# A change to a kernel

A Trainium2 kernel in Tile for eight cores. Each change is traced through the code before it is run; then its result is given, and at the end why.

## The inputs

From the reference program:

~~~python
D_MODEL = 1024
BATCH = 1
SEQ = 1024
DEPTH = 1
D_MIX = D_MODEL
D_HGRN = D_MIX // 2
D_CONV = D_MIX - D_HGRN
HGRN_HEAD_DIM = 128
HGRN_HEADS = D_HGRN // HGRN_HEAD_DIM
CHUNK = 64
CONV_WIDTH = 31
CONV_PAD = CONV_WIDTH // 2
N_IN = 5 * D_HGRN + 2 * D_CONV
PEER_HEADS = 8
PEER_KEYS = 128
PEER_EXPERTS = PEER_KEYS * PEER_KEYS
PEER_TOPK = 16
PEER_DKEY = 256
PEER_HALF = PEER_DKEY // 2
PEER_BLOCK = 128
EPS = 1e-6
kernel_name = 'hgrn2_conformer_peer_hybrid_encoder'
_drawn_inputs = setup_float32
def setup_float32(seed: int = 0) -> dict:
    key = jax.random.key(0)
    ks = jax.random.split(key, 24)
    nrm = jax.random.normal
    f32 = jnp.float32
    Dm = D_MODEL
    return {
        'x': nrm(ks[0], (BATCH, SEQ, Dm), f32),
        'c': nrm(ks[1], (BATCH, Dm), f32),
        'ada_w': nrm(ks[2], (DEPTH, Dm, 6 * Dm), f32) * (0.5 * Dm ** -0.5),
        'ada_b': nrm(ks[3], (DEPTH, 6 * Dm), f32) * 0.02,
        'norm_mix_g': 1.0 + 0.05 * nrm(ks[4], (DEPTH, Dm), f32),
        'w_in': nrm(ks[5], (DEPTH, Dm, N_IN), f32) * Dm ** -0.5,
        'lb_gamma_fwd': 0.1 * nrm(ks[6], (DEPTH + 1, D_HGRN), f32),
        'lb_gamma_bwd': 0.1 * nrm(ks[7], (DEPTH + 1, D_HGRN), f32),
        'hgrn_norm_g': 1.0 + 0.05 * nrm(ks[8], (DEPTH, D_HGRN), f32),
        'conv_w': nrm(ks[9], (DEPTH, CONV_WIDTH, D_CONV), f32) * CONV_WIDTH ** -0.5,
        'conv_b': 0.02 * nrm(ks[10], (DEPTH, D_CONV), f32),
        'conv_ln_g': 1.0 + 0.05 * nrm(ks[11], (DEPTH, D_CONV), f32),
        'conv_ln_b': 0.02 * nrm(ks[12], (DEPTH, D_CONV), f32),
        'w_out': nrm(ks[13], (DEPTH, D_MIX, Dm), f32) * D_MIX ** -0.5,
        'norm_ffn_g': 1.0 + 0.05 * nrm(ks[14], (DEPTH, Dm), f32),
        'peer_wq': nrm(ks[15], (DEPTH, Dm, PEER_HEADS * PEER_DKEY), f32) * Dm ** -0.5,
        'peer_keys1': nrm(ks[16], (DEPTH, PEER_KEYS, PEER_HALF), f32) * PEER_HALF ** -0.5,
        'peer_keys2': nrm(ks[17], (DEPTH, PEER_KEYS, PEER_HALF), f32) * PEER_HALF ** -0.5,
        'peer_u': nrm(ks[18], (DEPTH, PEER_EXPERTS, Dm), f32) * Dm ** -0.5,
        'peer_v': nrm(ks[19], (DEPTH, PEER_EXPERTS, Dm), f32),
        'final_ada_w': nrm(ks[20], (Dm, 2 * Dm), f32) * (0.5 * Dm ** -0.5),
        'final_ada_b': 0.02 * nrm(ks[21], (2 * Dm,), f32),
        'final_norm_g': 1.0 + 0.05 * nrm(ks[22], (Dm,), f32),
    }
def setup_float32(seed=0):
    import zlib
    import numpy as np
    out = dict(_drawn_inputs(seed))
    spreads = {}
    factors = {'norm_mix_g': 2.798,
     'lb_gamma_fwd': 8.0,
     'lb_gamma_bwd': 8.0,
     'hgrn_norm_g': 3.813,
     'conv_b': 16.163,
     'conv_ln_g': 11.946,
     'conv_ln_b': 29.683,
     'norm_ffn_g': 3.073}
    for name, (base, spread) in spreads.items():
        noise = np.random.default_rng([zlib.crc32(name.encode()), seed]).standard_normal(out[name].shape)
        drawn = base * np.exp(spread * noise) if base else spread * noise
        out[name] = __import__('jax').numpy.asarray(drawn.astype(out[name].dtype))
    for name, factor in factors.items():
        out[name] = (out[name] * factor).astype(out[name].dtype)
    return out
def setup_inputs():
    return {k: jnp.asarray(v).astype(jnp.bfloat16) for k, v in setup_float32(0).items()}
~~~

## The kernel

This version passes the check below. Parts that the changes do not touch are left out, as marked.

~~~python
import numpy as np
import ml_dtypes
import concourse.bass as bass
import concourse.tile as tile
from concourse import mybir
from concourse.kernels.custom_comms.mesh import tile_mesh_einops_device
F32 = mybir.dt.float32
BF = mybir.dt.bfloat16
I32 = mybir.dt.int32
ALU = mybir.AluOpType
ACT = mybir.ActivationFunctionType
AX = mybir.AxisListType
ALL = ("core_a", "core_b", "hbm")
RG = [list(range(8))]
D = 1024
EPS = 1e-6
SCALE = 120000.0
BASEQ = 512.0
def input_shard_spec():
    return {
        "peer_u": (None, ALL, None),
        "peer_v": (None, ALL, None),
        "ada_w": (None, None, ALL),
        "ada_b": (None, ALL),
        "final_ada_w": (None, ALL),
        "final_ada_b": (ALL,),
    }
def kernel(tc, ins, outs):
# ... lines 29 to 50 left out
    fin_d = nc.inline_tensor(fin_np.astype(ml_dtypes.bfloat16), "fin_c")
# ... lines 52 to 62 left out
    with es:
        persist = es.enter_context(tc.sbuf_pool(name="persist", bufs=1))
        psA = es.enter_context(tc.psum_pool(name="psA", bufs=1))
        psT = es.enter_context(tc.psum_pool(name="psT", bufs=2))
        def pa(name):
            return psA.tile([128, 512], F32, tag="a", name=name, bufs=4)
        def pt(name):
            return psT.tile([128, 1024], BF, tag="t", name=name)
        def pf2(name):
            return psA.tile([128, 2048], BF, tag="f", name=name, bufs=1)
        POOL, PE, DVE, SCA = (mybir.EngineType.Pool, mybir.EngineType.PE, mybir.EngineType.DVE, mybir.EngineType.Activation)
        ident = persist.tile([128, 128], BF, name="ident")
        flags = persist.tile([128, 4], F32, name="flags")
        cmask = persist.tile([128, 128], I32, name="cmask")
        ones = persist.tile([128, 128], BF, name="ones")
        nc.vector.memset(ones[:], 1.0)
        epsb = persist.tile([128, 1], F32, name="epsb")
        nc.vector.memset(epsb[:], EPS)
        mhalf = persist.tile([128, 8], F32, name="mhalf")
        nc.vector.memset(mhalf[:], -0.5)
        uT = persist.tile([128, 16, 8, 128], BF, name="uT")
        h2f = persist.tile([128, 1024], F32, name="h2f")
        h2r = persist.tile([128, 8, 128], F32, name="h2r")
        g2bc = persist.tile([128, 1024], BF, name="g2bc")
        hn2T = [persist.tile([128, 4, 128], BF, name=f"hn2T{a}") for a in range(2)]
        iotai = persist.tile([128, 128], I32, name="iotai")
        keysT = persist.tile([128, 2, 128], BF, name="keysT")
# ... lines 90 to 93 left out
        def rsqrt(dst, src):
            n, w = src.shape
            nc.gpsimd.tensor_scalar(dst, src, EPS, None, ALU.add)
            nc.gpsimd.tensor_tensor(dst, dst, mhalf[0:n, 0:w], ALU.pow)
        def rsqrt_dve(dst, src):
            n, w = src.shape
            v, y, u = [fp.tile([128, 8], F32, name="nt", tag=f"nt{j}")[0:n, 0:w] for j in range(3)]
            nc.vector.tensor_scalar(v, src, EPS, None, ALU.add)
            nc.vector.tensor_scalar(u.bitcast(I32), v.bitcast(I32), 1, None, ALU.logical_shift_right)
            nc.vector.tensor_scalar(y.bitcast(I32), u.bitcast(I32), -1.0, float(0x5f3759df), ALU.mult, ALU.add)
            for it in range(3):
                nc.vector.tensor_mul(u, y, y)
                nc.vector.tensor_mul(u, u, v)
                nc.vector.tensor_scalar(u, u, -0.5, 1.5, ALU.mult, ALU.add)
                nc.vector.tensor_mul(dst if it == 2 else y, y, u)
        def rsqrt_act(dst, src):
            n = src.shape[0]
            nc.scalar.activation(dst, src, ACT.Ln, bias=epsb[0:n])
            nc.scalar.activation(dst, dst, ACT.Exp, scale=-0.5)
        smask = fp.tile([128, 512], BF, name="smask")
# ... lines 114 to 116 left out
        two = fp.tile([128, 128], BF, name="two")
# ... lines 118 to 120 left out
        vecc = fp.tile([8, 128], BF, name="vecc")
        veca = fp.tile([8, 128], BF, name="veca")
        vecb = fp.tile([12, 128], BF, name="vecb")
        vec2 = fp.tile([32, 128], BF, name="vec2")
        def vload(eng, tl, row, ap, n):
            eng.dma_start(out=tl[row:row + n, :], in_=ap.rearrange("(k p) -> k p", p=128))
        perm = fp.tile([128, 128], BF, name="perm")
        nc.sync.dma_start(out=perm[:], in_=perm_d[bass.ds(dirn, 1), :, :].rearrange("a p f -> (a p) f"))
        adaw = persist.tile([128, 8, 768], BF, name="adaw", tag="w16", bufs=3)
        fadaw = fp.tile([128, 8, 256], BF, name="fadaw", tag="h3")
        xs = persist.tile([128, 8, 1024], BF, name="xs", tag="w16", bufs=3)
# ... lines 132 to 136 left out
        pay = fp.tile([128, 8], F32, name="pay")
# ... lines 138 to 142 left out
        gath = persist.tile([128, 8, 8], F32, name="gath")
# ... lines 144 to 149 left out
        cw = fp.tile([124, 128], BF, name="cw")
# ... lines 151 to 155 left out
        kuT = fp.tile([128, 16, 128], BF, name="kuT")
        nc.gpsimd.memset(kuT[:], 0.0)
        sT = fp.tile([128, 8, 128], BF, name="sT", tag="r1")
# ... lines 159 to 161 left out
        def warm(n, rhs):
            wt = pa("warm")
            for _ in range(n):
                nc.tensor.matmul(wt[:], lhsT=ones[:], rhs=rhs, start=True, stop=True)
        colc = fp.tile([128, 8], F32, name="colc")
        tp = pf2("tpv")
        nc.tensor.transpose(tp[:, 0:8], vecc[:], ident[0:8, 0:8])
        nc.vector.tensor_copy(colc[:], tp[:, 0:8])
        csig = fp.tile([128, 8], F32, name="csig")
        nc.scalar.activation(csig[:], colc[:], ACT.Sigmoid)
        cact = fp.tile([128, 8], BF, name="cact")
        nc.vector.tensor_mul(cact[:], csig[:], colc[:])
        cola = fp.tile([128, 8], F32, name="cola")
        ps = pa("mv")
# ... lines 176 to 183 left out
        tp = pf2("tpa")
# ... lines 185 to 191 left out
        modC = persist.tile([128, 64], F32, name="modC")
        xT = persist.tile([128, 8, 8, 128], BF, name="xT", tag="w16", bufs=3)
        junk = fp.tile([128, 1024], BF, name="junk", tag="e4")
        junk2 = fp.tile([128, 1024], BF, name="junk2", tag="r5")
        ssx = [fp.tile([128, 2], F32, name=f"ssx{j}") for j in range(4)]
        rsx = [fp.tile([128, 2], F32, name=f"rsx{j}") for j in range(4)]
        def square(i):
            acc = ssx[i // 2][:, i % 2:i % 2 + 1]
            if i in (2, 3):
                nc.vector.tensor_tensor_reduce(junk2[:], xs[:, i, :], xs[:, i, :], 1.0 / D, 0.0, ALU.mult, ALU.add, acc)
            else:
                nc.scalar.activation(junk[:], xs[:, i, :], ACT.Square, scale=1.0 / 32, accum_out=acc)
        def xscale(i):
            for b in range(2):
                nc.vector.tensor_scalar(xs[:, i + b, :], xs[:, i + b, :], rsx[i // 2][:, b:b + 1], None, ALU.mult)
        def xtr(i):
            tp = pt("tpx")
            for k in range(8):
                nc.tensor.transpose(tp[:, k * 128:(k + 1) * 128], xs[:, i, k * 128:(k + 1) * 128], perm[:])
            return tp
        def xevac(i, tp, eng):
            eng(xT[:, i, :, :], tp[:].rearrange("p (k t) -> p k t", k=8))
        dgs = []
        for j in range(2):
            dg = persist.tile([128, 2, 31, 128], BF, name=f"dgm{j}", tag="w16", bufs=3)
            dgs.append(dg)
        def build_dg(m, a, b):
            W, n = slice(a, b), b - a
            nc.gpsimd.affine_select(out=dgs[m // 2][:, m % 2, W, :],
                                    in_=cwv[:, m, W].unsqueeze(2).broadcast_to([128, n, 128]),
                                    pattern=[[0, n], [-1, 128]], compare_op=ALU.is_equal, fill=0.0, base=0,
                                    channel_multiplier=1)
        square(0)
        wh = fp.tile([128, 3, 8, 128], BF, name="wh", tag="wh")
        xo = fp.tile([128, 1024], BF, name="xo")
        xh = fp.tile([32, 1024], BF, name="xh", tag="e3")
# ... lines 228 to 239 left out
        keys = fp.tile([128, 2, 128], BF, name="keys")
# ... lines 241 to 247 left out
        cwT = fp.tile([128, 124], BF, name="cwT")
        tp = pf2("tpc")
        nc.tensor.transpose(tp[:, 0:124], cw[:], ident[0:124, 0:124])
        warm(4, smask[:])
        col = fp.tile([128, 12], F32, name="col")
# ... lines 253 to 265 left out
        A1 = fp.tile([128, 8], F32, name="A1")
        nc.vector.scalar_tensor_tensor(A1[:], modC[:, 8:16], 1.0, col[:, 0:8], ALU.add, ALU.mult)
        wgc = persist.tile([128, 8, 1536], BF, name="wgc", tag="wgc")
# ... lines 269 to 274 left out
        un0 = persist.tile([128, 4, 1024], BF, name="un0", tag="ws")
# ... lines 276 to 278 left out
        B1b = fp.tile([128, 8], BF, name="B1b")
# ... lines 280 to 288 left out
        lbd = fp.tile([128, 4], F32, name="lbd")
        lb = fp.tile([128, 1], F32, name="lb")
        omlb = fp.tile([128, 1], F32, name="omlb")
        nomlb = fp.tile([128, 1], F32, name="nomlb")
# ... lines 293 to 303 left out
        wz = fp.tile([128, 8, 128], BF, name="wz", tag="bba")
        wqs = fp.tile([128, 8, 128], BF, name="wqs", tag="bbb")
# ... lines 306 to 310 left out
        def zproj(hf):
            ps = pzs[hf] = pa("pz")
            for k in range(8):
                nc.tensor.matmul(ps[:], lhsT=wz[:, k, :], rhs=xT[:, hf * 4:hf * 4 + 4, k, :], start=(k == 0), stop=(k == 7))
# ... lines 315 to 320 left out
        wv = fp.tile([128, 8, 128], BF, name="wv", tag="c1")
        bz = fp.tile([128, 4], F32, name="bz")
        ps = pa("pb1")
# ... lines 324 to 328 left out
        sso = fp.tile([128, 4], F32, name="sso")
        nc.gpsimd.memset(sso[:], 1.0)
        hoT = fp.tile([128, 8, 160], BF, name="hoT")
        ab = fp.tile([128, 2, 8, 2], F32, name="ab")
# ... lines 333 to 337 left out
        HS = [slice(0, 512), slice(512, 1024)]
        g1bc = fp.tile([128, 1024], BF, name="g1bc")
        g1d = fp.tile([128, 8, 128], BF, name="g1d", tag="abc")
        g1p = []
        def spread(hf):
            ps = pa("pbc")
            for kk in range(4):
                nc.tensor.matmul(ps[:, kk * 128:(kk + 1) * 128], lhsT=ones[:], rhs=g1d[:, hf * 4 + kk, :], start=True, stop=True)
            g1p.append(ps)
        def sso_squares():
            nc.scalar.activation(junk[:], xo[:], ACT.Square, scale=1.0 / 32, accum_out=sso[:, 0:1])
            nc.scalar.activation(junk[0:32, :], xh[:], ACT.Square, scale=1.0 / 32, accum_out=sso[0:32, 1:2])
            rsqrt(sso[:, 2:4], sso[:, 0:2])
        sg = fp.tile([128, 1024], F32, name="sg", tag="h1")
        qz = fp.tile([128, 1024], F32, name="qz", tag="h3")
        kf = fp.tile([128, 1024], BF, name="kf", tag="r5")
        logf = fp.tile([128, 1024], F32, name="logf", tag="h2")
        for hf in range(2):
# ... lines 356 to 366 left out
        for hf in range(2):
# ... lines 368 to 371 left out
        bvt = fp.tile([128, 128], BF, name="bvt")
        ps = pa("pb2")
# ... lines 374 to 378 left out
        xnm = fp.tile([128, 1024], BF, name="xnm", tag="bba")
        xnh = fp.tile([32, 1024], BF, name="xnh", tag="r2")
        nc.vector.tensor_scalar(xnm[:], xo[:], sso[:, 2:3], None, ALU.mult)
        nc.vector.tensor_scalar(xnh[:], xh[:], sso[0:32, 3:4], None, ALU.mult)
        vv = fp.tile([128, 8, 128], BF, name="vv", tag="r4")
        def values(hf):
            ps = pa("pv")
            for i in range(4):
                o = ps[:, i * 128:(i + 1) * 128]
                for k in range(8):
                    nc.tensor.matmul(o, lhsT=xT[:, hf * 4 + i, k, :], rhs=wv[:, k, :], start=(k == 0), stop=False)
                nc.tensor.matmul(o, lhsT=two[:], rhs=bvt[:], start=False, stop=True)
            return ps
        def vcopy(hf, ps):
            nc.scalar.copy(vv[:, hf * 4:(hf + 1) * 4, :], ps[:].rearrange("p (i t) -> p i t", i=4))
        bb = fp.tile([128, 1024], F32, name="bb", tag="bb2")
        def scan_b(hf):
            nc.vector.tensor_tensor_scan(bb[:, HS[hf]], smask[:], logf[:, HS[hf]], 0.0, ALU.mult, ALU.add)
        def queries_mm(hf):
            ps = pa("pq")
            for k in range(8):
                nc.tensor.matmul(ps[:], lhsT=wqs[:, k, :], rhs=xT[:, hf * 4:hf * 4 + 4, k, :], start=(k == 0), stop=(k == 7))
            return ps
        qh = fp.tile([128, 1024], F32, name="qh")
        def queries_act(hf, ps):
            nc.scalar.activation(qz[:, HS[hf]], ps[:], ACT.Tanh, scale=0.5, bias=bz[:, 2:3])
            nc.scalar.activation(qh[:, HS[hf]], ps[:], ACT.Identity, scale=0.5, bias=bz[:, 2:3])
        def queries_mul(hf):
            nc.vector.scalar_tensor_tensor(qf[:, HS[hf]], qz[:, HS[hf]], 1.0, qh[:, HS[hf]], ALU.add, ALU.mult)
        abc = fp.tile([128, 128, 8], F32, name="abc", tag="abc")
        zz = fp.tile([128, 3, 16, 64], BF, name="zz", tag="wh")
        b3 = bb[:].rearrange("p (n c) -> p n c", c=64)
        bm = fp.tile([128, 16, 64], F32, name="bm", tag="h2")
        bl = fp.tile([128, 16, 64], F32, name="bl", tag="h1")
        e1 = fp.tile([128, 1024], BF, name="e1", tag="e1")
        e2 = fp.tile([128, 1024], BF, name="e2", tag="e2")
        e3 = fp.tile([128, 1024], BF, name="e3", tag="e3")
        e4 = fp.tile([128, 1024], BF, name="e4", tag="e4")
# ... lines 417 to 419 left out
        an = [fp.tile([128, 8], F32, name=f"an{j}") for j in range(2)]
# ... lines 421 to 424 left out
        def mk_bl(hf, eng):
            eng.tensor_tensor(bl[:, N8[hf], :], b3[:, N8[hf], 63:64].broadcast_to([128, 8, 64]), b3[:, N8[hf], :], ALU.subtract)
        def mk_bm(hf, eng):
            eng.tensor_tensor(bm[:, N8[hf], :], b3[:, N8[hf], :], b3[:, N8[hf], 31:32].broadcast_to([128, 8, 64]), ALU.subtract)
        def exp_state(hf):
            nc.scalar.activation(e4[:, HS[hf]], blf[:, HS[hf]], ACT.Exp)
            nc.scalar.activation(an[hf][:], b3[:, N8[hf], 63], ACT.Exp)
        def exp_1(hf):
            nc.scalar.activation(e1[:, HS[hf]], bmf[:, HS[hf]], ACT.Exp)
        def exp_2(hf):
            nc.scalar.activation(e2[:, HS[hf]], bmf[:, HS[hf]], ACT.Exp, scale=-1.0)
        def exp_3(hf):
            nc.scalar.activation(e3[:, HS[hf]], bb[:, HS[hf]], ACT.Exp)
        def mk_ku(hf):
            nc.vector.tensor_mul(ku[:, HS[hf]], kf[:, HS[hf]], e4[:, HS[hf]])
        def tr_ku(hf):
            tp = pt("tku")
            for i in range(4):
                nc.tensor.transpose(tp[:, i * 128:(i + 1) * 128], ku[:, hf * 512 + i * 128:hf * 512 + (i + 1) * 128], ident[:])
            return tp
        def cp_ku(hf, tp):
            for par in range(2):
                P = slice(64 * par, 64 * par + 64)
                nc.scalar.copy(kuT[P, hf * 8 + par:hf * 8 + 8:2, :], tp[P, 0:512].rearrange("p (i t) -> p i t", i=4))
        def mk_abc(hf):
            nc.gpsimd.tensor_copy(abc[:, :, 1:8], an[hf][:, 1:8].unsqueeze(1).broadcast_to([128, 128, 7]))
        def updates(hf):
            pu = psA.tile([128, 128, 8], F32, name="pu", tag="f", bufs=1)
            for j in range(8):
                n = hf * 8 + j
                for b in range(2):
                    V = slice(64 * b, 64 * b + 64)
                    nc.tensor.matmul(pu[:, V, j], lhsT=kuT[:, n, :], rhs=vv[:, n // 2, V], start=True, stop=True)
            return pu
        def scan_s(hf, pu):
            if hf == 1:
                nc.vector.scalar_tensor_tensor(pu[:, :, 0], Sb0[:].rearrange("p (d n) -> p d n", n=8)[:, :, 7], an[1][:, 0:1],
                                               pu[:, :, 0], ALU.mult, ALU.add)
            nc.vector.tensor_tensor_scan((Sb0, Sb1)[hf][:], abc[:].rearrange("p d n -> p (d n)"),
                                         pu[:].rearrange("p d n -> p (d n)"), 0.0, ALU.mult, ALU.add)
        def mk_rel(hf):
            H, N = HS[hf], N8[hf]
            nc.vector.tensor_mul(qr[:, H], qf[:, H], e1[:, H])
            nc.vector.tensor_mul(zz[:, 0, N, 0:32], kf3[:, N, 0:32], e23[:, N, 0:32])
            nc.vector.tensor_mul(zz[:, 1, N, 32:64], kf3[:, N, 32:64], e23[:, N, 32:64])
            nc.vector.tensor_copy(zz[:, 2, N, 32:64], qr3[:, N, 32:64])
        def mk_qe(hf):
            nc.vector.tensor_mul(qe[:, HS[hf]], qf[:, HS[hf]], e3[:, HS[hf]])
        def scores_mm(hf):
            ps = pa("psc")
            for i in range(4):
                t = hf * 4 + i
                kr1, kr2, qr2 = [zz[:, j, 2 * t:2 * t + 2, :].rearrange("p n c -> p (n c)") for j in range(3)]
                nc.tensor.matmul(ps[:, i * 128:(i + 1) * 128], lhsT=kr1,
                                 rhs=qr[:, t * 128:(t + 1) * 128], start=True, stop=False)
                nc.tensor.matmul(ps[:, i * 128:(i + 1) * 128], lhsT=kr2, rhs=qr2, start=False, stop=True)
            return ps
        def scores_mask(hf, ps):
            nc.vector.copy_predicated(sT[:, hf * 4:(hf + 1) * 4, :], cmask[:].unsqueeze(1).broadcast_to([128, 4, 128]), ps[:].rearrange("p (i t) -> p i t", i=4))
        def outputs(hf, eng):
            ps = pa("po")
            for i in range(4):
                t = hf * 4 + i
                nc.tensor.matmul(ps[:, i * 128:(i + 1) * 128], lhsT=vv[:, t, :], rhs=sT[:, t, :], start=True, stop=False)
                for j in range(0 if t else 1, 2):
                    n = 2 * t + j
                    nc.tensor.matmul(ps[:, i * 128 + j * 64:i * 128 + (j + 1) * 64], lhsT=SbS[(n - 1) // 8][:, :, (n - 1) % 8],
                                     rhs=qe[:, n * 64:(n + 1) * 64], start=False, stop=(j == 1))
            for i in range(4):
                t = hf * 4 + i
                eng(osend[:, bass.ds(dirn * (7 - 2 * t) + t, 1), :].rearrange("p a t -> p (a t)"), ps[:, i * 128:(i + 1) * 128])
        sgate = fp.tile([128, 4, 128], F32, name="sgate", tag="qh")
        gs = fp.tile([128, 4, 128], F32, name="gs", tag="c1")
        hc = [fp.tile([128, 160], BF, name=f"hc{m}") for m in range(4)]
        cy = fp.tile([128, 4, 128], F32, name="cy", tag="bb2")
        cyb = fp.tile([128, 4, 128], BF, name="cyb")
        def gate_mm(ps, ms):
            for m in ms:
                for k in range(8):
                    nc.tensor.matmul(ps[:, m * 128:(m + 1) * 128], lhsT=wg[:, k, m * 128:(m + 1) * 128],
                                     rhs=hoT[:, k, 16:144], start=(k == 0), stop=(k == 7))
        def gate_act(ps):
            nc.scalar.activation(gs[:], ps[:].rearrange("p (m t) -> p m t", m=4), ACT.Tanh, scale=0.5)
        def gate_mul(ps):
            nc.vector.scalar_tensor_tensor(sgate[:], gs[:], 1.0, ps[:].rearrange("p (m t) -> p m t", m=4), ALU.add, ALU.mult)
        def conv_in_mm(m):
            pz = pa("pca")
            for k in range(8):
                nc.tensor.matmul(pz[:, 160:320], lhsT=wc[:, k, 512 + m * 128:512 + (m + 1) * 128],
                                 rhs=hoT[:, k, :], start=(k == 0), stop=(k == 7))
            for k in range(8):
                nc.tensor.matmul(pz[:, 0:160], lhsT=wc[:, k, m * 128:(m + 1) * 128],
                                 rhs=hoT[:, k, :], start=(k == 0), stop=(k == 7))
            return pz
        def conv_in_mul(m, pz):
            csg = fp2.tile([128, 160], F32, name="csg")
            nc.scalar.activation(csg[:], pz[:, 160:320], ACT.Tanh, scale=0.5)
            nc.vector.scalar_tensor_tensor(hc[m][:], csg[:], 1.0, pz[:, 0:160], ALU.add, ALU.mult)
        def conv(m):
            pc = pa("pcv")
            for w in range(31):
                nc.tensor.matmul(pc[:, 0:128], lhsT=dgs[m // 2][:, m % 2, w, :], rhs=hc[m][:, w + 1:w + 129],
                                 start=(w == 0), stop=(w == 30))
            nc.scalar.activation(cyb[:, m, :], pc[:, 0:128], ACT.Identity, bias=col2[:, 20 + m:21 + m])
            nc.scalar.activation(cy[:, m, :], pc[:, 0:128], ACT.Identity, bias=col2[:, 20 + m:21 + m])
# ... lines 530 to 537 left out
        nc.scalar.preload_act_table_set("exp_and_others")
        tpo = pt("tpo")
        for k in range(8):
            nc.tensor.transpose(tpo[:, k * 128:(k + 1) * 128], xnm[:, k * 128:(k + 1) * 128], ident[:])
        tph = pf2("tph")
        for k in range(8):
            nc.tensor.transpose(tph[:, k * 32:(k + 1) * 32], xnh[:, k * 128:(k + 1) * 128], ident[0:32, 0:32])
        pq0 = queries_mm(0)
        tp0 = tr_ku(0)
# ... lines 547 to 561 left out
        Sb0 = fp.tile([128, 1024], BF, name="Sb0", tag="r3")
        Sb1 = fp.tile([128, 1024], BF, name="Sb1", tag="h3")
        SbS = [s_[:].rearrange("p (d n) -> p d n", n=8) for s_ in (Sb0, Sb1)]
        hal = fp.tile([128, 8, 32], F32, name="hal")
        hal4 = hal[:].rearrange("p k (a b) -> p k a b", b=16)
        abb = [ab[:, j].unsqueeze(3).broadcast_to([128, 8, 2, 16]) for j in range(2)]
        nc.vector.tensor_tensor(hal4, tph[:, 0:256].rearrange("p (k a b) -> p k a b", k=8, b=16), abb[0], ALU.mult)
        nc.vector.tensor_tensor(hoT[:].rearrange("p k (a b) -> p k a b", b=16)[:, :, 0::9, :], hal4, abb[1], ALU.add)
        for k in range(8):
            nc.vector.tensor_scalar(hoT[:, k, 16:144], tpo[:, k * 128:(k + 1) * 128], A1[:, k:k + 1], B1[:, k:k + 1], ALU.mult, ALU.add)
        qf = fp.tile([128, 1024], BF, name="qf", tag="r2")
        queries_mul(0)
# ... lines 574 to 600 left out
        osend = fp.tile([128, 8, 128], BF, name="osend", tag="r5")
        outputs(0, nc.scalar.copy)
        pz1 = conv_in_mm(1)
        conv_in_mul(1, pz1)
        pg = pa("pg")
        gate_mm(pg, range(4))
        gate_act(pg)
# ... lines 608 to 612 left out
        wo = persist.tile([128, 8, 1024], BF, name="wo", tag="w16", bufs=3)
        for a in range(2):
            nc.sync.dma_start(out=wo[:, a * 4:(a + 1) * 4, :], in_=w_out[a * 512:(a + 1) * 512, :].rearrange("(k p) c -> p k c", p=128))
        orecv = fp.tile([128, 8, 128], BF, name="orecv", tag="r2")
        tile_mesh_einops_device(tc, orecv[:], osend[:], rearrange="R p S t -> S p R t", replica_groups=RG)
        build_dg(3, 16, 31)
        nc.gpsimd.iota(iotai[:], [[1, 128]], base=0, channel_multiplier=0)
        def u_transpose(c, act):
            un = un0[:, c, :] if c < 4 else un1[:, c - 4, :]
            tp = pt("tu")
            for k in range(8):
                nc.tensor.transpose(tp[:, k * 128:(k + 1) * 128], un[:, k * 128:(k + 1) * 128], ident[:])
            eng = nc.scalar.copy if act else nc.vector.tensor_copy
            eng(uT[:, c, :, :], tp[:].rearrange("p (k t) -> p k t", k=8))
        col2 = fp.tile([128, 32], F32, name="col2")
        tp = pt("tpc")
        nc.tensor.transpose(tp[:, 0:32], vec2[:], ident[0:32, 0:32])
        conv_in_mul(2, pz2)
        gate_mul(pg)
# ... lines 632 to 634 left out
        fng = persist.tile([128, 8], F32, name="fng")
        nc.vector.tensor_copy(fng[:], col2[:, 8:16])
        hng = fp.tile([128, 4], F32, name="hng")
        nc.vector.tensor_scalar(hng[:], col2[:, 16:20], 0.5, None, ALU.mult)
        hgb = fp.tile([128, 8], F32, name="hgb")
        nc.vector.tensor_scalar(hgb[:], col2[:, 24:32], 0.5, None, ALU.mult)
        A2 = fp.tile([128, 8], F32, name="A2")
        nc.vector.scalar_tensor_tensor(A2[:], modC[:, 32:40], 1.0, col2[:, 0:8], ALU.add, ALU.mult)
        pz3 = conv_in_mm(3)
        conv_in_mul(3, pz3)
# ... lines 645 to 647 left out
        of = fp.tile([128, 4, 128], F32, name="of", tag="h1")
        osq = fp.tile([128, 4, 128], BF, name="osq", tag="r1")
        oT = fp.tile([128, 8, 128], BF, name="oT", tag="e1")
        ol = fp.tile([128, 512], F32, name="ol", tag="h2")
        for m in range(4):
            nc.vector.tensor_add(of[:, m, :], orecv[:, m, :], orecv[:, 4 + m, ::-1])
        wqt = [persist.tile([128, 8, 1024], BF, name=f"wq{j}", tag="w16", bufs=3) for j in range(2)]
        un1 = persist.tile([128, 12, 1024], BF, name="un1", tag="wgc")
        def load_wq(j):
            nc.vector.tensor_copy(wqt[j][0:1, 0, 0:1], of[0:1, 0, 0:1])
            nc.sync.dma_start(out=wqt[j][:], in_=wq[:, j * 1024:(j + 1) * 1024].rearrange("(k p) c -> p k c", p=128))
        def load_un1(b):
            nc.sync.dma_start(out=un1[:, 6 * b:6 * b + 6, :],
                              in_=ins["peer_u"][0][512 + 768 * b:1280 + 768 * b, :].rearrange("(c p) d -> p c d", p=128))
        nc.vector.tensor_copy(un1[0:1, 0, 0:1], of[0:1, 0, 0:1])
# ... lines 663 to 665 left out
        conv(1)
        pon = pa("pon")
        nc.tensor.matmul(pon[:], lhsT=ones[:], rhs=osq[:].rearrange("p m t -> p (m t)"), start=True, stop=True)
        nc.scalar.preload_act_table_set("natural_log_exp_and_others")
        rsqrt_act(ol[:], pon[:])
# ... lines 671 to 676 left out
        for j in range(2):
            tp = pt("tpk")
            nc.tensor.transpose(tp[:, 0:128], keys[:, j, :], ident[:])
            nc.vector.tensor_copy(keysT[:, j, :], tp[:, 0:128])
        conv(3)
        load_wq(1)
        load_un1(1)
        pm = pa("pmu")
        for m in range(4):
            nc.tensor.matmul(pm[:, 0:128], lhsT=ones[:], rhs=cyb[:, m, :], start=(m == 0), stop=(m == 3))
        pmix = [pa("pmix0"), pa("pmix1")]
        for hf in range(2):
            nc.tensor.matmul(pmix[hf][:], lhsT=ident[:], rhs=xo[:, HS[hf]], start=True, stop=False)
        cd = fp.tile([128, 4, 128], F32, name="cd", tag="r3")
        nc.vector.scalar_tensor_tensor(cd[:], pm[:, 0:128].unsqueeze(1).broadcast_to([128, 4, 128]), -1.0 / 512, cy[:],
                                       ALU.mult, ALU.add)
        csq = fp.tile([128, 4, 128], BF, name="csq", tag="r5")
        nc.scalar.activation(csq[:], cd[:], ACT.Square, scale=512.0 ** -0.5)
        u_transpose(0, 0)
        pv2 = pa("pvar")
        for m in range(4):
            nc.tensor.matmul(pv2[:, 0:128], lhsT=ones[:], rhs=csq[:, m, :], start=(m == 0), stop=(m == 3))
        crs = fp.tile([128, 128], F32, name="crs")
        rsqrt_act(crs[:], pv2[:, 0:128])
        nc.scalar.preload_act_table_set("exp_and_others")
        for hf in range(2):
# ... lines 703 to 705 left out
        cs = fp.tile([128, 4, 128], F32, name="cs", tag="e2")
        for m in range(4):
            nc.scalar.activation(cs[:, m, :], cd[:, m, :], ACT.Tanh, scale=hgb[:, m:m + 1], bias=hgb[:, 4 + m:5 + m])
        cl = fp.tile([128, 4, 128], F32, name="cl", tag="c1")
        for m in range(4):
            nc.vector.tensor_scalar(cl[:, m, :], cd[:, m, :], hgb[:, m:m + 1], hgb[:, 4 + m:5 + m], ALU.mult, ALU.add)
        for a in range(2):
            M = slice(2 * a, 2 * a + 2)
            nc.vector.scalar_tensor_tensor(oT[:, 4 + 2 * a:6 + 2 * a, :], cs[:, M, :], 1.0, cl[:, M, :], ALU.add, ALU.mult)
        nc.scalar.preload_act_table_set("natural_log_exp_and_others")
        for c in (1, 2):
            u_transpose(c, 0)
        ss2 = fp.tile([128, 4], F32, name="ss2")
        junk = fp.tile([128, 1024], BF, name="junk", tag="r2")
        for hf in range(2):
            for k in (4, 5):
                nc.tensor.matmul(pmix[hf][:], lhsT=oT[:, k, :], rhs=wo[:, k, HS[hf]], start=False, stop=False)
        for hf in range(2):
            for k in (6, 7):
                nc.tensor.matmul(pmix[hf][:], lhsT=oT[:, k, :], rhs=wo[:, k, HS[hf]], start=False, stop=(k == 7))
            nc.scalar.activation(junk[:, HS[hf]], pmix[hf][:], ACT.Square, scale=1.0 / 32, accum_out=ss2[:, hf:hf + 1])
        nc.vector.tensor_scalar(ss2[:, 2:3], ss2[:, 0:1], EPS, None, ALU.add)
        for c in (3, 4):
            u_transpose(c, 0)
        nc.scalar.activation(ss2[:, 3:4], ss2[:, 1:2], ACT.Ln, bias=ss2[:, 2:3])
        nc.scalar.activation(ss2[:, 3:4], ss2[:, 3:4], ACT.Exp, scale=-0.5)
        hnb = [fp.tile([128, 512], BF, name=f"hnb{j}", tag=f"e{3 + j}") for j in range(2)]
        nc.vector.tensor_scalar(hnb[0][:], pmix[0][:], ss2[:, 3:4], None, ALU.mult)
        nc.scalar.activation(hnb[1][:], pmix[1][:], ACT.Copy, scale=ss2[:, 3:4])
        th2 = [pt("th2a"), pt("th2b")]
        for k in range(8):
            nc.tensor.transpose(th2[k // 4][:, k % 4 * 128:(k % 4 + 1) * 128], hnb[k // 4][:, k % 4 * 128:(k % 4 + 1) * 128], ident[:])
        for k in range(4):
            nc.vector.tensor_scalar(hn2T[0][:, k, :], th2[0][:, k * 128:(k + 1) * 128], A2[:, k:k + 1], modC[:, 24 + k:25 + k], ALU.mult, ALU.add)
            nc.scalar.activation(hn2T[1][:, k, :], th2[1][:, k * 128:(k + 1) * 128], ACT.Identity, scale=A2[:, 4 + k:5 + k],
                                 bias=modC[:, 28 + k:29 + k])
        for hf in range(2):
            nc.vector.tensor_copy(h2f[:, HS[hf]], pmix[hf][:])
        for q in range(8):
            nc.sync.dma_start(out=h2r[:, q, :], in_=h2f[q * 16:(q + 1) * 16, :].rearrange("a (j c) -> a j c", j=8))
        for c in range(5, 10):
            u_transpose(c, 1)
        f0.__exit__(None, None, None)
        hall = persist.tile([128, 2, 8, 4, 128], BF, name="hall", tag="w16", bufs=3)
        for hf in range(2):
            tile_mesh_einops_device(tc, hall[:, hf], hn2T[hf][:], repeat="R p k t -> S p R k t", replica_groups=RG)
        qa = tc.manual_schedule(engines={PE, SCA})
        qa.__enter__()
        skey = persist.tile([128, 16, 128], F32, name="skey", tag="ws")
        def queries(m4):
            ps = pa("pqy")
            for j in range(4):
                m = m4 * 4 + j
                for k in range(8):
                    nc.tensor.matmul(ps[:, j * 128:(j + 1) * 128], lhsT=wqt[m // 8][:, k, (m % 8) * 128:(m % 8 + 1) * 128],
                                     rhs=hn2T[k // 4][:, k % 4, :], start=(k == 0), stop=(k == 7))
            qTb = fp2.tile([128, 512], BF, name="qTb")
            nc.scalar.copy(qTb[:], ps[:])
            return qTb
        def key_scores(m4, qTb):
            ps2 = pa("psy")
            for j in range(4):
                m = m4 * 4 + j
                nc.tensor.matmul(ps2[:, j * 128:(j + 1) * 128], lhsT=qTb[:, j * 128:(j + 1) * 128],
                                 rhs=keysT[:, m % 2, :], start=True, stop=True)
            nc.vector.scalar_tensor_tensor(
                skey[:, m4 * 4:(m4 + 1) * 4, :].bitcast(I32), ps2[:].rearrange("p (j n) -> p j n", j=4).bitcast(I32),
                -128, iotai[:].unsqueeze(1).broadcast_to([128, 4, 128]), ALU.bitwise_and, ALU.bitwise_or)
# ... lines 774 to 780 left out
        for a in range(2):
            vt = persist.tile([128, 8, 1024], BF, name=f"vt{a}", tag="w16", bufs=3)
            nc.gpsimd.tensor_copy(vt[0:1, 0, 0:1], hall[0:1, 1, 0, 0, 0:1])
            nc.sync.dma_start(out=vt[:], in_=ins["peer_v"][0][a * 1024:(a + 1) * 1024, :].rearrange("(c p) d -> p c d", p=128))
            vts.append(vt)
        front.close()
        pp = es.enter_context(tc.sbuf_pool(name="peer", bufs=1, reuse_waits="tile"))
        pp2 = es.enter_context(tc.sbuf_pool(name="peer2", bufs=2, reuse_waits="tile"))
        Ag = pp.tile([128, 16, 8, 8, 16], BF, name="Ag")
        tops = pp.tile([128, 16, 16], F32, name="tops")
        for m in range(16):
            tmp = pp2.tile([128, 128], F32, name="tmp")
            nc.vector.max(tops[:, m, 0:8], skey[:, m, :])
            nc.vector.match_replace(tmp[:], tops[:, m, 0:8], skey[:, m, :], -3e38)
            nc.vector.max(tops[:, m, 8:16], tmp[:])
        t4 = tops[:].rearrange("p (h s) j -> p h s j", s=2)
        rng = pp.tile([128, 16], F32, name="rng")
        nc.vector.tensor_sub(rng[:], tops[:, :, 0], tops[:, :, 15])
        r2 = rng[:].rearrange("p (h s) -> p h s", s=2)
        rs = pp.tile([128, 8], F32, name="rs")
        nc.vector.tensor_add(rs[:], r2[:, :, 0], r2[:, :, 1])
        nc.vector.tensor_scalar(rs[:], rs[:], 1e-30, 1.0 / SCALE, ALU.max, ALU.mult)
        ri = pp.tile([128, 8], F32, name="ri")
        nc.vector.reciprocal(ri[:], rs[:])
        ids = pp.tile([128, 16, 16], I32, name="ids")
        nc.vector.tensor_scalar(ids[:], tops[:].bitcast(I32), 127, None, ALU.bitwise_and)
        dif = pp.tile([128, 16, 16], F32, name="dif")
        nc.vector.tensor_tensor(dif[:], tops[:], tops[:, :, 15:16].broadcast_to([128, 16, 16]), ALU.subtract)
        qi = pp.tile([128, 16, 16], I32, name="qi")
        nc.vector.tensor_tensor(dif[:].rearrange("p (h s) j -> p h (s j)", s=2),
                                dif[:].rearrange("p (h s) j -> p h (s j)", s=2),
                                ri[:].unsqueeze(2).broadcast_to([128, 8, 32]), ALU.mult)
        nc.vector.tensor_scalar(qi[:], dif[:], BASEQ / 2, None, ALU.add)
        pk = pp.tile([128, 16, 16], I32, name="pk")
        nc.vector.tensor_scalar(qi[:], qi[:], 14, None, ALU.logical_shift_left)
# ... lines 816 to 818 left out
        fin = pp.tile([128, 8, 16], F32, name="fin")
        for h in range(8):
            cand = pp2.tile([128, 16, 16], I32, name="cand", tag="oa")
            nc.gpsimd.tensor_tensor(cand[:], pk[:, 2 * h, :].unsqueeze(2).broadcast_to([128, 16, 16]),
                                    pk[:, 2 * h + 1, :].unsqueeze(1).broadcast_to([128, 16, 16]), ALU.add)
            cf = cand[:].rearrange("p a b -> p (a b)").bitcast(F32)
            nc.vector.max(fin[:, h, 0:8], cf)
            tmp2 = pp2.tile([128, 256], F32, name="tmp2", tag="ob")
# ... lines 827 to 829 left out
        sl1 = pp.tile([128, 8, 16], I32, name="sl1", tag="dif")
        sl2 = pp.tile([128, 8, 16], I32, name="sl2", tag="qi")
        slq = pp.tile([128, 8, 16], I32, name="slq", tag="pk")
# ... lines 833 to 835 left out
        sc = pp.tile([128, 8, 16], F32, name="sc")
        nc.vector.tensor_tensor(sc[:], slq[:], slq[:, :, 0:1].broadcast_to([128, 8, 16]), ALU.subtract)
        nc.vector.tensor_tensor(sc[:], sc[:], rs[:].unsqueeze(2).broadcast_to([128, 8, 16]), ALU.mult)
        slT = pp.tile([128, 3, 128], BF, name="slT")
        ex = pp.tile([128, 8, 16], F32, name="ex")
        def routing_end():
            zs = pp.tile([128, 8], F32, name="zs")
            nc.vector.reduce_sum(zs[:], ex[:], axis=AX.X)
            zr = pp.tile([128, 8], F32, name="zr")
            nc.vector.reciprocal(zr[:], zs[:])
            slots = pp.tile([128, 3, 8, 16], BF, name="slots")
            nc.vector.tensor_tensor(slots[:, 2, :, :], ex[:], zr[:].unsqueeze(2).broadcast_to([128, 8, 16]), ALU.mult)
            nc.vector.tensor_copy(slots[:, 0, :, :], sl1[:])
            nc.vector.tensor_copy(slots[:, 1, :, :], sl2[:])
            tp = pt("tsl")
            for j in range(3):
                nc.tensor.transpose(tp[:, j * 128:(j + 1) * 128], slots[:, j, :, :].rearrange("p h j -> p (h j)"), ident[:])
            nc.vector.tensor_copy(slT[:], tp[:, 0:384].rearrange("p (j t) -> p j t", j=3))
        irep = pp.tile([128, 128, 16], BF, name="irep")
        nc.gpsimd.iota(irep[:], [[1, 128], [0, 16]], base=0, channel_multiplier=0, allow_small_or_imprecise_dtypes=True)
        wrs = []
        wrall = persist.tile([128, 3, 8, 16, 32], BF, name="wrall", tag="wgc")
        wsends = []
        def w_build(step):
            ch, sub = divmod(step, 2)
            if sub == 0:
                wsends.append((pp if ch % 2 == 0 else persist).tile([128, 8, 16, 32], BF, name="wsend", tag="ws"))
            wsend = wsends[ch]
            tt0 = ch * 32 + sub * 16
            def bc16(j):
                return slT[:, j, tt0:tt0 + 16].unsqueeze(1).broadcast_to([128, 128, 16])
            oa = pp2.tile([128, 128, 16], BF, name="oa")
            ob = pp2.tile([128, 128, 16], BF, name="ob")
            nc.vector.tensor_tensor(ob[:], irep[:], bc16(1), ALU.is_equal)
            nc.vector.tensor_tensor(oa[:], irep[:], bc16(0), ALU.is_equal)
            nc.vector.tensor_tensor(oa[:], oa[:], bc16(2), ALU.mult)
            for t4i in range(4):
                ps = pa("pw")
                for j in range(4):
                    t = t4i * 4 + j
                    nc.tensor.matmul(ps[:, j * 128:(j + 1) * 128], lhsT=ob[:, :, t], rhs=oa[:, :, t], start=True, stop=True)
                t0 = sub * 16 + t4i * 4
                nc.scalar.copy(wsend[:, :, :, t0:t0 + 4].rearrange("p S c t -> p (S c) t"),
                               ps[:].rearrange("p (t e) -> p e t", t=4))
            if sub == 1:
                wr = wrall[:, ch] if ch < 3 else pp.tile([128, 8, 16, 32], BF, name="wr3", tag="ws")[:]
                tile_mesh_einops_device(tc, wr, wsend[:], rearrange="R p S c t -> S p R c t", replica_groups=RG)
                wrs.append(wr)
        def spread_all(dst, src):
            dg = pp2.tile([128, 8, 128], BF, name="dg8", tag="oa")
            nc.vector.tensor_tensor(dg[:], ident[:].unsqueeze(1).broadcast_to([128, 8, 128]),
                                    src.unsqueeze(2).broadcast_to([128, 8, 128]), ALU.mult)
            for hf in range(2):
                ps = pa("pbc")
                for kk in range(4):
                    nc.tensor.matmul(ps[:, kk * 128:(kk + 1) * 128], lhsT=ones[:], rhs=dg[:, hf * 4 + kk, :], start=True, stop=True)
                nc.scalar.copy(dst[:, hf * 512:(hf + 1) * 512], ps[:])
        gfc = pp.tile([128, 8], F32, name="gfc")
        nc.vector.scalar_tensor_tensor(gfc[:], modC[:, 56:64], 1.0, fng[:], ALU.add, ALU.mult)
        for hf in range(2):
            for c in range(16):
                if hf == 0 and c < 6:
                    u_transpose(c + 10, 1)
                ps = pa("pact")
                for k in range(8):
                    nc.tensor.matmul(ps[:], lhsT=uT[:, c, k, :],
                                     rhs=hall[:, k // 4, hf * 4:(hf + 1) * 4, k % 4, :], start=(k == 0), stop=(k == 7))
                nc.scalar.activation(Ag[:, c, :, hf * 4:(hf + 1) * 4, :],
                                     ps[:].rearrange("p (R q t) -> p q R t", R=4, q=8), ACT.Gelu)
                if hf == 0 and c == 10:
                    nc.scalar.activation(ex[:], sc[:], ACT.Exp)
                if hf == 0 and c == 12:
                    routing_end()
                if hf == 0 and c == 13:
                    spread_all(g2bc, modC[:, 40:48])
                step = 16 * hf + c - 15
                if 0 <= step < 16 and step % 2 == 0:
                    w_build(step // 2)
        qa.__exit__(None, None, None)
        ym = tc.manual_schedule(engines={PE, SCA, DVE})
        ym.__enter__()
        finc = persist.tile([128, 2, 128], BF, name="finc")
        nc.sync.dma_start(out=finc[:], in_=fin_d[:, :, :])
        G2 = pp2.tile([128, 128], F32, name="G2", tag="tmp")
        gfs = pp.tile([128, 2, 128], BF, name="gfs")
        ssl = [pp.tile([128, 2], F32, name=f"ssl{q}") for q in range(8)]
        zts = [pp.tile([128, 128], F32, name=f"zt{q}") for q in range(8)]
        ys = [pp.tile([128, 128], BF, name=f"ys{q}") for q in range(8)]
        oalls = persist.tile([128, 8, 8, 128], BF, name="oalls", tag="w16", bufs=3)
        outq = out[0].rearrange("(r t) d -> r (t d)", r=8)
        def last_gains():
            nc.vector.tensor_copy(G2[:], finc[:, 0, :])
            g8 = pp.tile([128, 2, 8], BF, name="g8")
            nc.vector.tensor_copy(g8[:, 0, :], gfc[:])
            nc.vector.tensor_copy(g8[:, 1, :], modC[:, 48:56])
            g8T = pp.tile([8, 2, 128], BF, name="g8T")
            for j in range(2):
                tp = pt("tg8")
                nc.tensor.transpose(tp[0:8, 0:128], g8[:, j, :], ident[:])
                nc.vector.tensor_copy(g8T[:, j, :], tp[0:8, 0:128])
            ps = pa("pgf")
            for j in range(2):
                nc.tensor.matmul(ps[:, j * 128:(j + 1) * 128], lhsT=finc[0:8, 1, :], rhs=g8T[:, j, :], start=True, stop=True)
            nc.vector.tensor_copy(gfs[:], ps[:, 0:256].rearrange("p (j c) -> p j c", j=2))
        def weigh(q):
            wr = wrs[q // 2].rearrange("p R c t -> p c R t")[:, :, :, q % 2 * 16:q % 2 * 16 + 16]
            nc.vector.tensor_tensor(Ag[:, :, q, :, :], Ag[:, :, q, :, :], wr, ALU.mult)
        def expert_sum(q, between):
            ysend = pp2.tile([128, 1024], BF, name="ysend", tag="oa")
            for hf in range(2):
                if hf == 1:
                    between()
                ps = pa("py")
                for c in range(16):
                    nc.tensor.matmul(ps[:], lhsT=Ag[:, c, q, :, :].rearrange("p R t -> p (R t)"),
                                     rhs=vts[c // 8][:, c % 8, HS[hf]], start=(c == 0), stop=(c == 15))
                nc.vector.tensor_mul(ysend[:, HS[hf]], ps[:], g2bc[:, HS[hf]])
            tile_mesh_einops_device(tc, ys[q][:], ysend[:], reduce="R (S a) (j c) -> S (a j) c", op=ALU.add,
                                    sizes={"j": 8}, replica_groups=RG)
        def residual(q):
            nc.vector.tensor_add(zts[q][:], ys[q][:], h2r[:, q, :])
            zj = pp2.tile([128, 128], BF, name="zj")
            nc.scalar.activation(zj[:], zts[q][:], ACT.Square, scale=1.0 / 32, accum_out=ssl[q][:, 0:1])
        def norm(q):
            pn = psA.tile([128, 2, 512], F32, tag="f", name="pn", bufs=1)
            nc.tensor.matmul(pn[:, 0, 0:1], lhsT=G2[:], rhs=ssl[q][:, 0:1], start=True, stop=True)
            rsqrt_act(ssl[q][:, 1:2], pn[:, 0, 0:1])
            zl = pp2.tile([128, 128], F32, name="zl")
            zo = pp2.tile([128, 128], BF, name="zo")
            nc.vector.scalar_tensor_tensor(zl[:], zts[q][:], ssl[q][:, 1:2], gfs[:, 0, :], ALU.mult, ALU.mult)
            nc.vector.tensor_add(zo[:], zl[:], gfs[:, 1, :])
            oall = oalls[:, q]
            tile_mesh_einops_device(tc, oall, zo[:], repeat="R p d -> S p R d", replica_groups=RG)
            nc.sync.dma_start(out=outq[:, q * 16 * D:(q + 1) * 16 * D].rearrange("r (p c) -> p r c", p=128), in_=oall)
        weigh(0)
        nc.scalar.preload_act_table_set("natural_log_exp_and_others")
        for q in range(8):
            if q < 7:
                weigh(q + 1)
            def between(q=q):
                if q == 0:
                    last_gains()
                else:
                    norm(q - 1)
            if q:
                residual(q - 1)
            expert_sum(q, between)
        residual(7)
        norm(7)
        ym.__exit__(None, None, None)
~~~

## The check

Each version is built for the chip and then run in the instruction-level simulator with its race detector on. The run must end, and the outputs must be finite and agree with the reference within bounds. A version can fail by a data race, a semaphore race, a deadlock, NaN or inf, wrong values, a read of memory that it has not written, or a refusal by the build. The simulator fills memory that was never written with NaN and refuses most reads of bytes that still belong to an earlier tile. Tile gives a tile its slot at its first write; tiles of one tag take their slots in the order in which the code first writes them, while other ready work may be reordered; a deadlock over slots is found when the kernel is built. The race detector takes semaphore waits and drains, with what follows from them, as order. Queue order serves between TensorE's matmuls and transposes, except in the row-tile case below; on another engine it does not order a compute instruction's write after an earlier compute instruction's read, whatever the distance. It also counts as data races, when nothing orders them, two engines on one PSUM bank and 32-partition quadrant, reads included; two matmuls from different row tiles of one tiling mode into one bank and quadrant; and two Pool instructions in which different Q7 cores both read or both write the same 16 partitions, the cores being counted from each operand's start partition. A wait on an engine's compute instruction covers its earlier compute instructions. Most reads of SBUF or PSUM bytes last written under another tensor's name are refused, padding included.

## Change 1, to the kernel above

~~~diff
--- before.py
+++ after.py
@@ -892,37 +892,13 @@
                 nc.scalar.copy(dst[:, hf * 512:(hf + 1) * 512], ps[:])
         gfc = pp.tile([128, 8], F32, name="gfc")
         nc.vector.scalar_tensor_tensor(gfc[:], modC[:, 56:64], 1.0, fng[:], ALU.add, ALU.mult)
-        for hf in range(2):
-            for c in range(16):
-                if hf == 0 and c < 6:
-                    u_transpose(c + 10, 1)
-                ps = pa("pact")
-                for k in range(8):
-                    nc.tensor.matmul(ps[:], lhsT=uT[:, c, k, :],
-                                     rhs=hall[:, k // 4, hf * 4:(hf + 1) * 4, k % 4, :], start=(k == 0), stop=(k == 7))
-                nc.scalar.activation(Ag[:, c, :, hf * 4:(hf + 1) * 4, :],
-                                     ps[:].rearrange("p (R q t) -> p q R t", R=4, q=8), ACT.Gelu)
-                if hf == 0 and c == 10:
-                    nc.scalar.activation(ex[:], sc[:], ACT.Exp)
-                if hf == 0 and c == 12:
-                    routing_end()
-                if hf == 0 and c == 13:
-                    spread_all(g2bc, modC[:, 40:48])
-                step = 16 * hf + c - 15
-                if 0 <= step < 16 and step % 2 == 0:
-                    w_build(step // 2)
-        qa.__exit__(None, None, None)
-        ym = tc.manual_schedule(engines={PE, SCA, DVE})
-        ym.__enter__()
         finc = persist.tile([128, 2, 128], BF, name="finc")
         nc.sync.dma_start(out=finc[:], in_=fin_d[:, :, :])
         G2 = pp2.tile([128, 128], F32, name="G2", tag="tmp")
         gfs = pp.tile([128, 2, 128], BF, name="gfs")
         ssl = [pp.tile([128, 2], F32, name=f"ssl{q}") for q in range(8)]
         zts = [pp.tile([128, 128], F32, name=f"zt{q}") for q in range(8)]
-        ys = [pp.tile([128, 128], BF, name=f"ys{q}") for q in range(8)]
-        oalls = persist.tile([128, 8, 8, 128], BF, name="oalls", tag="w16", bufs=3)
-        outq = out[0].rearrange("(r t) d -> r (t d)", r=8)
+        ysum = pp.tile([128, 128], F32, name="ysum")
         def last_gains():
             nc.vector.tensor_copy(G2[:], finc[:, 0, :])
             g8 = pp.tile([128, 2, 8], BF, name="g8")
@@ -940,7 +916,35 @@
         def weigh(q):
             wr = wrs[q // 2].rearrange("p R c t -> p c R t")[:, :, :, q % 2 * 16:q % 2 * 16 + 16]
             nc.vector.tensor_tensor(Ag[:, :, q, :, :], Ag[:, :, q, :, :], wr, ALU.mult)
-        def expert_sum(q, between):
+        for hf in range(2):
+            for c in range(16):
+                if hf == 0 and c < 6:
+                    u_transpose(c + 10, 1)
+                ps = pa("pact")
+                for k in range(8):
+                    nc.tensor.matmul(ps[:], lhsT=uT[:, c, k, :],
+                                     rhs=hall[:, k // 4, :, k % 4, hf * 64:(hf + 1) * 64], start=(k == 0), stop=(k == 7))
+                nc.scalar.activation(Ag[:, c, hf * 4:(hf + 1) * 4, :, :],
+                                     ps[:].rearrange("p (R q t) -> p q R t", R=8, q=4), ACT.Gelu)
+                if hf == 0 and c == 10:
+                    nc.scalar.activation(ex[:], sc[:], ACT.Exp)
+                if hf == 0 and c == 12:
+                    routing_end()
+                if hf == 0 and c == 13:
+                    spread_all(g2bc, modC[:, 40:48])
+                step = 16 * hf + c - 15
+                if 0 <= step < 16 and step % 2 == 0:
+                    w_build(step // 2)
+                if hf == 1 and c == 12:
+                    weigh(0)
+                if hf == 1 and c == 13:
+                    last_gains()
+        qa.__exit__(None, None, None)
+        ym = tc.manual_schedule(engines={PE, SCA, DVE})
+        ym.__enter__()
+        oalls = persist.tile([128, 8, 8, 128], BF, name="oalls", tag="w16", bufs=3)
+        outq = out[0].rearrange("(r t) d -> r (t d)", r=8)
+        def expert_sum(q, between, yr):
             ysend = pp2.tile([128, 1024], BF, name="ysend", tag="oa")
             for hf in range(2):
                 if hf == 1:
@@ -949,11 +953,15 @@
                 for c in range(16):
                     nc.tensor.matmul(ps[:], lhsT=Ag[:, c, q, :, :].rearrange("p R t -> p (R t)"),
                                      rhs=vts[c // 8][:, c % 8, HS[hf]], start=(c == 0), stop=(c == 15))
+                if hf == 0 and q:
+                    residual(q - 1, yr)
                 nc.vector.tensor_mul(ysend[:, HS[hf]], ps[:], g2bc[:, HS[hf]])
-            tile_mesh_einops_device(tc, ys[q][:], ysend[:], reduce="R (S a) (j c) -> S (a j) c", op=ALU.add,
-                                    sizes={"j": 8}, replica_groups=RG)
-        def residual(q):
-            nc.vector.tensor_add(zts[q][:], ys[q][:], h2r[:, q, :])
+            yrecv = pp2.tile([128, 8, 128], BF, name="yrecv", tag="ob")
+            tile_mesh_einops_device(tc, yrecv[:], ysend[:], rearrange="R (S a) (j c) -> S (a j) R c", sizes={"j": 8}, replica_groups=RG)
+            return yrecv
+        def residual(q, yrecv):
+            nc.vector.reduce_sum(ysum[:], yrecv[:].rearrange("p R c -> p c R"), axis=AX.X)
+            nc.vector.tensor_add(zts[q][:], ysum[:], h2r[:, q, :])
             zj = pp2.tile([128, 128], BF, name="zj")
             nc.scalar.activation(zj[:], zts[q][:], ACT.Square, scale=1.0 / 32, accum_out=ssl[q][:, 0:1])
         def norm(q):
@@ -967,19 +975,15 @@
             oall = oalls[:, q]
             tile_mesh_einops_device(tc, oall, zo[:], repeat="R p d -> S p R d", replica_groups=RG)
             nc.sync.dma_start(out=outq[:, q * 16 * D:(q + 1) * 16 * D].rearrange("r (p c) -> p r c", p=128), in_=oall)
-        weigh(0)
         nc.scalar.preload_act_table_set("natural_log_exp_and_others")
+        yr = None
         for q in range(8):
             if q < 7:
                 weigh(q + 1)
             def between(q=q):
-                if q == 0:
-                    last_gains()
-                else:
+                if q:
                     norm(q - 1)
-            if q:
-                residual(q - 1)
-            expert_sum(q, between)
-        residual(7)
+            yr = expert_sum(q, between, yr)
+        residual(7, yr)
         norm(7)
         ym.__exit__(None, None, None)
~~~

### Trace

1. The hunks, in order.
 - Hunk 1: the `pact` loop leaves its old place. The tiles `finc`, `G2`, `gfs`, `ssl`, `zts` and the function `last_gains` now come before it. `ys` (8 tiles) goes, `ysum` [128,128] F32 comes, and `oalls` and `outq` move down.
 - Hunk 2: the `pact` loop returns after `weigh`. Its `rhs` is `hall[:, k // 4, :, k % 4, hf*64:(hf+1)*64]` and its target is `Ag[:, c, hf*4:(hf+1)*4, :, :]`. `weigh(0)` comes at hf 1, c 12 and `last_gains()` at hf 1, c 13, both inside `qa`. `expert_sum` gains `yr`.
 - Hunk 3: `residual(q - 1, yr)` goes between the hf 0 matmuls and the `ysend` multiply. The reduce collective becomes a rearrange into `yrecv` (pp2, tag "ob"), and `residual` sums over R.
 - Hunk 4: the last loop passes `yr`, and `between` only calls `norm`.

2. Matmul operand shapes. `hall` is [128, 2, 8, 4, 128], that is (p, k half, R, k, t). The new slice is [128, 8, 64], 512 moving columns for `ps` [128,512] F32, one bank. The outer step is 4*128 = 512 elements inside the partition's row. The Trainium skill allows up to 512 moving columns and one bank per output. Legal.

3. Do tokens land where `weigh` expects them? Column R*64 + q'*16 + t of half hf is token hf*64 + q'*16 + t of rank R. The view `"p (R q t) -> p q R t"` with R=8, q=4 is [128,4,8,16], and the target slice is also [128,4,8,16].
 - hf 0, q' 0: tokens 0..15 in Ag slot 0.
 - hf 0, q' 3: tokens 48..63 in slot 3.
 - hf 1, q' 3: tokens 112..127 in slot 7.
 `weigh(q)` takes `wrs[q // 2]` columns `q % 2 * 16` onward, and `w_build` places token `ch*32 + sub*16 + t`, which is q*16 + t. The old form put the same tokens in the same slots. Both halves together fill all of Ag.

4. Is everything that `weigh(0)` reads ready at hf 1, c 12? It reads Ag slot 0 for all 16 c, written over hf 0 with c 0..15; under the old split by rank this would have been too early, and the new split by tokens makes it complete. `wrs[0]` is appended by `w_build(1)`. With `step = 16*hf + c - 15`, `w_build(0)` is at hf 0, c 15, `w_build(1)` at hf 1, c 1, and `w_build(7)` at hf 1, c 13. So `wrs` holds 3 entries at c 12 (`w_build(5)` at c 9 appended the third), and index 0 exists.

5. Does `weigh(0)` collide with later Gelu writes? ScalarE at c 12..15 of hf 1 writes slots 4..7; `weigh(0)` writes slot 0. The addresses are disjoint. A tracker coarser than that would only add waits on instructions already earlier in the code. The Ag reads by matmuls come later, in `expert_sum`.

6. Could `weigh(0)` stall `qa` into a cycle? It waits on the chunk 0 collective, which depends on `w_build(0)` and `w_build(1)` on every core. Those PE and ScalarE instructions precede it in the code, and neither needs `weigh(0)`. VectorE work of `w_build(7)` may be queued behind it, but the chunk 0 collective needs none of that work. No cycle.

7. `last_gains` inside `qa`.
 - `G2` has tag "tmp" (2 slots), after the 16 `tmp` tiles of the top-k loop, all read there.
 - `finc` is a persist tile with its DMA before the loop; its readers wait on that DMA.
 - `g8` reads `gfc`, written just before, and `modC`.
 - Each `tg8` transpose writes `tp[0:8, 0:128]`, and the copy reads exactly that; `pgf` columns 0..255 are written and read.
 PE waits for VectorE's `g8`, which waits for nothing behind PE's later work. `pt` has 2 slots and `pa` 4, each released by a copy that precedes the next demand.
 The three names `G2`, `gfs` and `finc` are thus written before `norm(0)` reads them.

8. `oalls` (tag "w16") is first written in `norm(0)`, after `hall`, `vt0` and `vt1`. It takes the `hall` slot once the last `pact` matmul is done. All those matmuls come earlier in the code, so moving the `tile()` call changes nothing.

9. The rearrange. `ysend` is [128,1024] BF: "(S a) (j c)" with j=8 gives S 8, a 16, c 128. The result "(a j) R c" is [128,8,128], the shape of `yrecv`. The old reduce used "S (a j) c" with the same `sizes`, so the destination partition is a*8 + j in both. `h2r[:, q, :]` was filled from 16 rows as "a j c", so its partition is also a*8 + j, and the residual lines up. The callee accepts `sizes` and `rearrange`, since both appear in calls of the kernel.

10. Does the split of partition (a j) build a bad DMA pattern? The Trainium skill's DMA page warns that an SBUF-side pattern whose non-leading dim steps partitions mis-addresses. Here a and j merge into one destination partition dim, 128 rows with row step one, while the source reads 16 rows with j as an element step. Such a legal form exists, as the `h2r` DMA shows. Which form the helper emits is not printed, so this stays a residual doubt.

11. Slots of `yrecv`. Tag "ob" holds 128*16*2 = 4096 bytes per slot because of `ob`; `yrecv` needs 8*128*2 = 2048. The order of first writes is ob(0..7), then yrecv(0..7).
 - yrecv(0) and yrecv(1) take the slots of the `ob` tiles of `w_build(6)` and `w_build(7)`, whose matmuls come before.
 - yrecv(q) needs yrecv(q-2) released; `residual(q-2)` is issued in `expert_sum(q-1)`, before collective q.
 Middle trip q=4: yrecv(4) needs `residual(2)`, issued in `expert_sum(3)`. Last: `residual(7, yr)` reads yrecv(7) after the loop. The arrival of peers' data in a recycled slot rests on the helper's handshake; its body is not printed, though `orecv` in tag "r2" is also a recycled destination.

12. Order in `ym`, with PE, ScalarE and VectorE in code order. Trip q=1:
 - VectorE: `weigh(2)`, `reduce_sum` of yrecv(0), add, `ysend` multiply hf 0, then `norm(0)` arithmetic, `ysend` multiply hf 1.
 - PE: `py` hf 0, `pn`, `py` hf 1.
 - ScalarE: Square, Ln, Exp.
 `reduce_sum` waits on collective 0, whose `ysend` multiplies on all cores are in trip 0. `pn` waits on Square, which waits on the add; the add needs no `py`. VectorE's hf 0 multiply waits only on `py` hf 0. No loop. In q=0 both `if hf == 0 and q` and `if q` skip, so `yr = None` is never read.

13. The new VectorE operands. `yrecv` viewed "p c R" is [128,128,8], summed along the last axis to `ysum` [128,128] F32 from BF input, all in SBUF. The output is F32, so no low-precision accumulation. The add then takes `ysum` and `h2r[:, q, :]`, both from partition 0. `ysum` is one shared tile: the write of trip q after the read of trip q-1 is a same-engine dependency that the scheduler sees under one name and waits on. The sum over R is now kept in F32 where `ys` held BF, so accuracy does not fall.

14. Space and tables. `ys` frees 8*256 bytes and `ysum` adds 512; nothing else grows. The `natural_log_exp_and_others` preload still follows the last Gelu and precedes the first Ln; `last_gains` and `weigh` use no activation.

15. Weighing. No printed line yields a race, a stale read or a cycle. The riskiest new access is the read of `yrecv` in a recycled "ob" slot filled by peers, closed by `residual(q - 1, yr)` being issued before collective q+1 is reached, with two slots. What remains is how the unseen helper lowers the "(a j)" split in a rearrange. The forecast is a pass.

Verdict before the run: it passes the check (chance of passing: 83 in 100).

### Result

The version passed the check.

## Why change 1 passed

A near version read memory that it had not written, or went out of bounds:

~~~text
concourse.bass_interp.WorkerFailure: Worker process crashed during simulation: 1 (exit code 1), 2 (exit code 1), 3 (exit code 1), 4 (exit code 1), 5 (exit code 1), 6 (exit code 1), 7 (exit code 1), 8 (exit code 1)
Worker 1 raised RuntimeError: Attempt to read data for sbuf tensor Ag_1581 (id: 144) accessed memory that's potentially conflicting with
- nomlb_403 (line 292, id: 66)
- wqs_437 (line 305, id: 68)
- xnm_574 (line 379, id: 81)
- e3_587 (line 415, 
~~~

From that version to this one:

~~~diff
--- before.py
+++ after.py
@@ -924,7 +924,7 @@
                 for k in range(8):
                     nc.tensor.matmul(ps[:], lhsT=uT[:, c, k, :],
-                                     rhs=hall[:, k // 4, hf * 4:(hf + 1) * 4, k % 4, :], start=(k == 0), stop=(k == 7))
-                nc.scalar.activation(Ag[:, c, :, hf * 4:(hf + 1) * 4, :],
-                                     ps[:].rearrange("p (R q t) -> p q R t", R=4, q=8), ACT.Gelu)
+                                     rhs=hall[:, k // 4, :, k % 4, hf * 64:(hf + 1) * 64], start=(k == 0), stop=(k == 7))
+                nc.scalar.activation(Ag[:, c, hf * 4:(hf + 1) * 4, :, :],
+                                     ps[:].rearrange("p (R q t) -> p q R t", R=8, q=4), ACT.Gelu)
                 if hf == 0 and c == 10:
                     nc.scalar.activation(ex[:], sc[:], ACT.Exp)
~~~

The place most easily broken is the early `weigh(0)` at `hf == 1 and c == 12`. It multiplies `Ag[:, :, q, :, :]` for q 0, all 16 c and all 8 ranks. At that point only c 0..12 of the second half have run. The line that keeps it right is `nc.scalar.activation(Ag[:, c, hf * 4:(hf + 1) * 4, :, :],` with `R=8, q=4`: the first half alone fills slots 0..3 for every c and every R, so slot 0 is complete.

In the near version the target was `Ag[:, c, :, hf * 4:(hf + 1) * 4, :]`. Each half filled four ranks of all eight slots, so at c 12 slot 0 still lacked ranks 4..7 for c 13, 14 and 15. Its run refuses a read of `Ag_1581` whose bytes conflict with older tiles such as `nomlb`, `wqs`, `xnm` and `e3`; the excerpt does not name the reading instruction, but `weigh(0)` is the only printed read of `Ag` before the loop has filled it. The rule comes from the check's text: most reads of bytes that still belong to an earlier tile are refused.

The `rhs` changed in step: `hall[:, k // 4, :, k % 4, hf * 64:(hf + 1) * 64]` gives all ranks' tokens hf*64 onward, so slot hf*4 + q' holds token hf*64 + q'*16 + t, which is still the token that `w_build` places for that slot.

On a chip. No chip run of this version is shown, and a pass in the simulator leaves that open.

The trace in hindsight. The forecast was right. Step 4 decided it, naming the split by rank as too early, with step 3 giving the token map. Step 4's counts hold: in the second half the step is 16 + c - 15, so `w_build(5)` at c 9 appends the third entry, and `w_build(6)` at c 11 appends none. Step 7 is false in one name: "The three names `G2`, `gfs` and `finc` are thus written before `norm(0)` reads them". `norm` reads `G2` and `gfs` but not `finc`, whose printed reads are all in `last_gains`; the conclusion stands. Step 11's order of first writes leaves out the eight `tmp2` tiles, which come before the `ob` tiles in tag "ob"; its slot argument stands. The run settles step 10's doubt over the "(a j)" rearrange and step 11's over the recycled slot, in the simulator only; both rested on the unprinted helper.

To carry over. When a consumer moves ahead of the end of a loop that fills its tile, check that the loop's split finishes the consumer's whole slice by then, and that the moving operand and the output view were re-split alike.
